# A change to a kernel

A Trainium2 kernel in Tile. Each change is traced through the code before it is run; then its result is given, and at the end why.

## The inputs

From the reference program:

~~~python
D_MODEL = 1024
BATCH = 1
SEQ = 512
DEPTH = 1
DEC_BATCH = 1
DEC_SEQ = 64
PAST_LEN = 128
CHUNK = 64
Q_BLOCK = 128
EPS = 1e-6
NEG = -1e30
D_MLSTM = D_MODEL
H_M = 4
DH_M = D_MLSTM // H_M
CONV_W = 4
H_A = 8
NOPE = 128
ROPE = 64
V_DIM = 128
Q_LORA = 384
KV_LORA = 256
D_ATT = H_A * V_DIM
ROPE_THETA = 10000.0
ATT_SCALE = (NOPE + ROPE) ** -0.5
SPLITS = (D_MLSTM, D_MLSTM, H_M, H_M, D_MLSTM, D_MLSTM, Q_LORA, KV_LORA, ROPE, D_ATT, D_MODEL, D_MODEL)
N_IN = D_MLSTM * 4 + H_M * 2 + Q_LORA + KV_LORA + ROPE + D_ATT + D_MODEL * 2
kernel_name = "mlstm_mla_gated_hybrid_stream_step"
_drawn_inputs = setup_inputs
def setup_inputs(seed: int = 0) -> dict:
    key = jax.random.key(seed)
    ks = jax.random.split(key, 32)
    f32 = jnp.float32
    def nrm(k, shape, scale):
        return jax.random.normal(k, shape, f32) * scale
    def gain(k, shape):
        return 1.0 + 0.02 * jax.random.normal(k, shape, f32)
    b_i = nrm(ks[0], (DEPTH, H_M), 0.1)
    b_f = jnp.linspace(3.0, 6.0, H_M, dtype=f32)[None, :] + nrm(ks[1], (DEPTH, H_M), 0.1)
    return {
        "x_prompt": nrm(ks[2], (BATCH, SEQ, D_MODEL), 1.0),
        "x_sample": nrm(ks[3], (DEC_BATCH, DEC_SEQ, D_MODEL), 1.0),
        "cache_ckv": nrm(ks[4], (DEPTH, DEC_BATCH, PAST_LEN, KV_LORA), 1.0),
        "cache_kr": nrm(ks[5], (DEPTH, DEC_BATCH, PAST_LEN, ROPE), 1.0),
        "state_conv": nrm(ks[6], (DEPTH, DEC_BATCH, CONV_W - 1, D_MLSTM), 1.0),
        "state_C": nrm(ks[7], (DEPTH, DEC_BATCH, H_M, DH_M, DH_M), 0.5),
        "state_n": nrm(ks[8], (DEPTH, DEC_BATCH, H_M, DH_M), 0.5),
        "state_m": nrm(ks[9], (DEPTH, DEC_BATCH, H_M), 1.0),
        "norm_g": gain(ks[10], (DEPTH, D_MODEL)),
        "w_in": nrm(ks[11], (DEPTH, D_MODEL, N_IN), D_MODEL ** -0.5),
        "b_if": jnp.concatenate([b_i, b_f], axis=-1),
        "conv_w": nrm(ks[12], (DEPTH, CONV_W, D_MLSTM), CONV_W ** -0.5),
        "conv_b": nrm(ks[13], (DEPTH, D_MLSTM), 0.02),
        "wq_m": nrm(ks[14], (DEPTH, H_M, DH_M, DH_M), DH_M ** -0.5),
        "wk_m": nrm(ks[15], (DEPTH, H_M, DH_M, DH_M), DH_M ** -0.5),
        "hnorm_g": gain(ks[16], (DEPTH, H_M, DH_M)),
        "qn_g": gain(ks[17], (DEPTH, Q_LORA)),
        "w_uq": nrm(ks[18], (DEPTH, Q_LORA, H_A * (NOPE + ROPE)), Q_LORA ** -0.5),
        "kvn_g": gain(ks[19], (DEPTH, KV_LORA)),
        "w_ukv": nrm(ks[20], (DEPTH, KV_LORA, H_A * (NOPE + V_DIM)), KV_LORA ** -0.5),
        "g_qn": gain(ks[21], (DEPTH, NOPE)),
        "g_qr": gain(ks[22], (DEPTH, ROPE)),
        "g_kn": gain(ks[23], (DEPTH, NOPE)),
        "g_kr": gain(ks[24], (DEPTH, ROPE)),
        "w_pm": nrm(ks[25], (DEPTH, D_MLSTM, D_MODEL), D_MLSTM ** -0.5),
        "w_pa": nrm(ks[26], (DEPTH, D_ATT, D_MODEL), D_ATT ** -0.5),
        "w_out": nrm(ks[27], (DEPTH, D_MODEL, D_MODEL), D_MODEL ** -0.5),
    }
def setup_inputs(seed=0):
    import zlib
    import numpy as np
    out = dict(_drawn_inputs(seed))
    spreads = {}
    factors = {'cache_kr': 3.616,
     'hnorm_g': 8.0,
     'qn_g': 8.0,
     'kvn_g': 2.88,
     'g_qn': 8.0,
     'g_qr': 8.0,
     'g_kn': 8.0}
    for name, (base, spread) in spreads.items():
        noise = np.random.default_rng([zlib.crc32(name.encode()), seed]).standard_normal(out[name].shape)
        drawn = base * np.exp(spread * noise) if base else spread * noise
        out[name] = __import__('jax').numpy.asarray(drawn.astype(out[name].dtype))
    for name, factor in factors.items():
        out[name] = (out[name] * factor).astype(out[name].dtype)
    return out
~~~

## The kernel

This version passes the check below. Parts that the changes do not touch are left out, as marked.

~~~python
from contextlib import ExitStack
import concourse.bass as bass
from concourse import mybir
from concourse._compat import with_exitstack
F32 = mybir.dt.float32
F32R = mybir.dt.float32r
BF16 = mybir.dt.bfloat16
AF = mybir.ActivationFunctionType
ALU = mybir.AluOpType
AX = mybir.AxisListType
P = 128
D = 1024
SEQ, DEC, PAST = 512, 64, 128
T = SEQ + DEC
TK = SEQ + PAST + DEC
TP = SEQ + P
H_M, DH = 4, 256
H_A, NOPE, ROPE, VD = 8, 128, 64, 128
QL, KL = 384, 256
QH = NOPE + ROPE
KB = D // P
EPS = 1e-6
NEG = -1e30
SCALE = float(QH) ** -0.5
HT = T // 2
START = "X0 A Q X1 C0 X2 B C1 S X3 X4 T0 L T1 T3 C3 C2 C4 T2 R T4 J"
PLAN = "G0 K0 Z0 H0 Z1 K1 H1 G2 G1 Z2 P0 H2 Z3 Z4 H3 G3 K2 P1 H4 G4 Z5 Z6 H5 G5 K3 Z7 P2 H6 H7 G6 G7 P3"
O_X, O_V, O_I, O_O, O_Z = 0, 1024, 2048, 2056, 3080
O_CQ, O_KV, O_ZA, O_GM, O_GA = 4104, 4488, 4808, 5832, 6856
TILES = [(0, 128), (128, 128), (256, 128), (384, 128), (512, 64)]
KTILES = [(0, 128), (128, 128), (256, 128), (384, 128), (512, 128), (640, 64)]
@with_exitstack
def layer(ctx: ExitStack, tc, A, O):
    nc = tc.nc
    act, dve, pool, pe, sp = nc.scalar, nc.vector, nc.gpsimd, nc.tensor, nc.sync
    PSUM = bass.MemoryType.PSUM
    def mkpool(es, name, bufs=1, **kw):
        return es.enter_context(tc.tile_pool(name=name, bufs=bufs, reuse_waits="tile", **kw))
# ... lines 39 to 47 left out
    def MM():
        return [pmm.tile([P, 512], F32, tag="mm", name="mm")[:, 0:HT] for _ in range(2)]
    def SA():
        return psa.tile([P, 512], F32, tag="sa", name="sa")
    def SK():
        return psk.tile([P, 512], F32, tag="sk", name="sk")
    HALVES = (slice(0, HT), slice(HT, T))
    ident = const.tile([P, P], F32, name="ident")
    sp.dma_start(ident, A["ident"])
    mhalf = const.tile([P, 8], F32, name="mhalf")
    dve.memset(mhalf, -0.5)
    def rsqrt_of(dst, ms, n):
        pool.tensor_tensor(dst, ms, mhalf[0:n, 0:dst.shape[-1]], op=ALU.pow)
    cols = const.tile([P, 82], F32, name="cols")
    gqn_c = const.tile([P, 1], F32, name="gqn_c")
    gkn_c = cols[:, 81:82]
    def load_cols(wp):
        rows = wp.tile([82, P], F32, name="rows")
        sp.dma_start(rows[0:24], A["state_conv"].rearrange("j (b p) -> (j b) p", p=P))
        sp.dma_start(rows[24:32], A["hnorm_g"].rearrange("h (e p) -> (h e) p", p=P))
        sp.dma_start(rows[32:64], A["conv_w"].rearrange("j (b p) -> (j b) p", p=P))
        sp.dma_start(rows[64:72], A["conv_b"].rearrange("o (b p) -> (o b) p", p=P))
        sp.dma_start(rows[72:80], A["state_n"].rearrange("h (e p) -> (h e) p", p=P))
        sp.dma_start(rows[80:81], A["g_qn"])
        sp.dma_start(rows[81:82], A["g_kn"])
        cps = SK()
        pe.transpose(cps[:, 0:82], rows, ident[0:82, 0:82])
        dve.tensor_copy(cols, cps[:, 0:82])
        dve.tensor_scalar(gqn_c, cols[:, 80:81], SCALE, None, ALU.mult)
    hhi = hpool.tile([P, KB, T], F32R, name="hhi")
    hlo = hpool.tile([P, KB, T], F32R, name="hlo")
    def split_of(hi, lo, src, eng=None):
        act.copy(hi, src)
        (eng or dve).tensor_tensor(lo, src, hi.bitcast(F32), op=ALU.subtract)
    def wload(srcs, nk, n, wp=None, unit=1024):
        wp = wp or wts
        shp = lambda t: t[:, 0:nk * n].rearrange("p (k c) -> p k c", k=nk)
        raw = shp(wts.tile([P, 6 * QH], F32, tag="raw", name="raw", bufs=2))
        o = 0
        for s in srcs:
            sp.dma_start(raw[:, o:o + s.shape[0] // P], s.rearrange("(k p) c -> p k c", p=P))
            o += s.shape[0] // P
        hi = shp(wp.tile([P, unit], F32R, tag="whi", name="whi", bufs=2))
        lo = shp(wp.tile([P, unit], F32R, tag="wlo", name="wlo", bufs=2))
        split_of(hi, lo, raw)
        return hi, lo
    def gemm_f(ps, w, x, nk, c0=0, k0=0):
        whi, wlo = w
        xhi, xlo = x
        trip = [(a, b, k) for a, b in ((whi, xhi), (whi, xlo), (wlo, xhi)) for k in range(nk)]
        for j, sl in enumerate(HALVES):
            for n, (a, b, k) in enumerate(trip):
                pe.matmul(ps[j], a[:, k0 + k, c0:c0 + P], b[:, k, sl], start=(n == 0), stop=(n == len(trip) - 1))
    def both(hs, ks):
        for i, x in enumerate((hhi, hlo)):
            pool.tensor_copy(hs[:, ks, i * DEC:(i + 1) * DEC], x[:, ks, SEQ:T].bitcast(F32))
    def gemm_s(out, ws, x, t0):
        trip = [(a[:, k], k0 + k) for k0, w in ws for a in w for k in range(a.shape[1])]
        for i, (a, k) in enumerate(trip):
            pe.matmul(out, x[:, k, t0:t0 + P], a, start=(i == 0), stop=(i == len(trip) - 1))
    def gemm_t(out, w, x, nk, t0, L, c0, n):
        whi, wlo = w
        xhi, xlo = x
        trip = [(a, b, k) for a, b in ((whi, xhi), (whi, xlo), (wlo, xhi)) for k in range(nk)]
        for i, (a, b, k) in enumerate(trip):
            pe.matmul(out, b[:, k, t0:t0 + L], a[:, k, c0:c0 + n],
                      start=(i == 0), stop=(i == len(trip) - 1))
    def fold(dst, ps):
        dve.tensor_copy(dst, ps[DEC:P])
        dve.tensor_tensor(dst, dst, ps[0:DEC], op=ALU.add)
    def fblock(wd, col, x):
        w = wload([wd[:, col:col + P]], KB, P)
        ps = MM()
        gemm_f(ps, w, x, KB)
        return ps
    hx = (hhi, hlo)
    acol = gp.tile([P, 5, 4], F32, name="acol")
    wst = gp.tile([P, 5, 4], F32, name="wst")
    emc = gp.tile([P, 5, 4], F32, name="emc")
    decB = gp.tile([P, 5, 4], F32, name="decB")
    gT = gp.tile([P, 2, 5, 4], F32, name="gT")
    dve.memset(gT[64:P, 0, 4], NEG)
    dve.memset(gT[64:P, 1, 4], 100.0)
    gscr = drm.tile([2, 20, P], F32, name="gscr")
    gmscr = drm.tile([KB, P, T], F32, name="gmscr")
    part = pp.tile([P, KB, T], F32, name="part")
    def gm_block(f, tg):
        z = fblock(A["w_in"], O_GM + f * P, hx)
        for j, sl in enumerate(HALVES):
            act.activation(tg[:, sl], z[j], AF.Tanh, scale=0.5)
        sp.dma_start(gmscr[f], tg)
    mla_es = ctx.enter_context(ExitStack())
    mp = mkpool(mla_es, "mla", side="right")
    cqhi = mp.tile([P, 3, T + DEC], F32R, name="cqhi")
    cqlo = mp.tile([P, 3, SEQ], F32R, name="cqlo")
    ckhi = mp.tile([P, 2, TK + DEC], F32R, name="ckhi")
    cklo = mp.tile([P, 2, TK - DEC], F32R, name="cklo")
    krhi = mp.tile([P, TK], F32R, name="krhi")
    krlo = mp.tile([P, TK], F32R, name="krlo")
    cgq = mp.tile([P, 5, ROPE], F32, name="cgq")
    sgq = mp.tile([P, 5, ROPE], F32, name="sgq")
    with ExitStack() as es:
        s0 = mkpool(es, "start0", side="right")
        s1 = mkpool(es, "start", side="right")
        sw = mkpool(es, "startw", side="right")
        s2 = mkpool(es, "start2", side="right")
        nB = s0.tile([P, D], F32, tag="nB", name="nB", bufs=1)
        ones = s0.tile([P, P], F32, name="ones")
        dve.memset(ones, 1.0)
        small = {}
        for name, n in (("qn_g", QL), ("kvn_g", KL), ("g_kr", ROPE), ("g_qr", ROPE), ("b_if", 8)):
            small[name] = s0.tile([P, n], F32, name=name + "_b")
        wrm = s2.tile([P, P], BF16, name="wrm")
        dve.memset(wrm, 0.0)
        wps = SK()
        for _ in range(60):
            pe.matmul(wps[:, 0:P], wrm, wrm, start=True, stop=True)
        cos2 = s2.tile([P, 5, ROPE], F32, name="cos2")
        sin2 = s2.tile([P, 5, ROPE], F32, name="sin2")
        cgk = s2.tile([P, 5, ROPE], F32, name="cgk")
        sgk = s2.tile([P, 5, ROPE], F32, name="sgk")
        gq = s2.tile([P, ROPE], F32, name="gq")
        def load_small():
            for name in list(small)[1:]:
                sp.dma_start(small[name], A[name].rearrange("o d -> (o d)").partition_broadcast(P))
            for tb, src in ((cos2, A["cos2"]), (sin2, A["sin2"])):
                sp.dma_start(tb, src)
            pool.tensor_scalar(gq, small["g_qr"], SCALE, None, ALU.mult)
            for cg, sg, g in ((cgk, sgk, small["g_kr"]), (cgq, sgq, gq)):
                pool.tensor_tensor(cg, cos2, g.unsqueeze(1).broadcast_to([P, 5, ROPE]), op=ALU.mult)
                for a, b in ((0, 32), (32, 0)):
                    pool.tensor_tensor(sg[:, :, a:a + 32], sin2[:, :, a:a + 32],
                                       g[:, b:b + 32].unsqueeze(1).broadcast_to([P, 5, 32]), op=ALU.mult)
        NKV = KL + ROPE
        wB = [sw.tile([P, KB, NKV + 8], F32R, name=f"wB{i}") for i in range(2)]
        wA = [sw.tile([P, KB, QL], F32R, name=f"wA{i}") for i in range(2)]
        hs = s2.tile([P, KB, P], F32R, name="hs")
        rif = s2.tile([P, KB, 8], F32, name="rif")
        def load_a():
            for k0 in range(0, KB, 2):
                raw = (part.rearrange("p f t -> p (f t)")[:, k0 * QL:(k0 + 2) * QL].rearrange("p (k c) -> p k c", k=2) if k0 < 6
                       else s1.tile([P, 2, QL], F32, tag="rawA", name="rawA", bufs=2))
                sp.dma_start(raw, A["w_in"][k0 * P:(k0 + 2) * P, O_CQ:O_CQ + QL].rearrange("(k p) c -> p k c", p=P))
                split_of(wA[0][:, k0:k0 + 2], wA[1][:, k0:k0 + 2], raw)
        def load_b():
            sp.dma_start(rif, A["w_in"][:, O_I:O_I + 8].rearrange("(k p) c -> p k c", p=P))
            split_of(wB[0][:, :, NKV:], wB[1][:, :, NKV:], rif)
            for k0 in range(0, KB, 2):
                raw = s1.tile([P, 2, QL], F32, tag="rawA", name="rawA", bufs=2)
                rv = raw[:, :, 0:NKV]
                sp.dma_start(rv, A["w_in"][k0 * P:(k0 + 2) * P, O_KV:O_KV + NKV].rearrange("(k p) c -> p k c", p=P))
                split_of(wB[0][:, k0:k0 + 2, 0:NKV], wB[1][:, k0:k0 + 2, 0:NKV], rv)
        def rope_t(dst, xr, cg, sg, n, L, eng):
            t = s2.tile([P, ROPE], F32, tag="rt", name="rt", bufs=2)
            eng.tensor_tensor(t[0:L, 0:32], xr[0:L, 32:64], sg[0:L, n, 0:32], op=ALU.mult)
            eng.tensor_tensor(t[0:L, 32:64], xr[0:L, 0:32], sg[0:L, n, 32:64], op=ALU.mult)
            eng.tensor_tensor(dst, xr[0:L], cg[0:L, n], op=ALU.mult)
            eng.tensor_tensor(dst, dst, t[0:L], op=ALU.add)
        def x_tile(n):
            t0, L = TILES[n]
            xt = s1.tile([P, D], F32, tag="xt", name="xt", bufs=3)
            sp.dma_start(xt[0:L], A["x_prompt"][t0:t0 + L] if n < 4 else A["x_sample"])
            if n == 0:
                sp.dma_start(nB, A["norm_g"].rearrange("o d -> (o d)").partition_broadcast(P))
            st = s1.tile([P, 8], F32, tag="st", name="st", bufs=3)
            xs = s1.tile([P, D], F32, tag="xs", name="xs", bufs=1)
            act.activation(xs[0:L], xt[0:L], AF.Square, scale=D ** -0.5, accum_out=st[0:L, 0:1])
            dve.tensor_scalar(st[0:L, 1:2], st[0:L, 0:1], EPS, None, ALU.add)
            rsqrt_of(st[0:L, 2:3], st[0:L, 1:2], L)
            dve.scalar_tensor_tensor(xs[0:L], xt[0:L], st[0:L, 2:3], nB[0:L], ALU.mult, ALU.mult)
            for q in range(2):
                ps = SA()
                for k in range(4):
                    kk = 4 * q + k
                    pe.transpose(ps[:, k * P:(k + 1) * P], xs[:, kk * P:(kk + 1) * P], ident)
                pv = ps.rearrange("p (k t) -> p k t", k=4)[:, :, 0:L]
                qk = slice(4 * q, 4 * q + 4)
# ... lines 225 to 227 left out
        def cq_tile(n):
            t0, L = TILES[n]
            ps = SK()
            cq = ps[0:L, 0:QL]
            cqn = s2.tile([P, QL], F32, tag="cqn", name="cqn", bufs=2)
            if n < 4:
                gemm_t(cq, wA, hx, KB, t0, L, 0, QL)
            else:
                gemm_s(ps[:, 0:QL], [(0, wA)], hs, 0)
                cq = cqn[0:L]
                fold(cq, ps[:, 0:QL])
            sq = s2.tile([P, QL], F32, tag="sq", name="sq", bufs=1)
            s4 = s2.tile([P, 2], F32, tag="s4", name="s4", bufs=2)
            act.activation(sq[0:L], cq, AF.Square, scale=QL ** -0.5, accum_out=s4[0:L, 0:1])
            dve.tensor_scalar(s4[0:L, 1:2], s4[0:L, 0:1], EPS, None, ALU.add)
            rsqrt_of(s4[0:L, 1:2], s4[0:L, 1:2], L)
            dve.scalar_tensor_tensor(cqn[0:L], cq, s4[0:L, 1:2], small["qn_g"][0:L], ALU.mult, ALU.mult)
            ps = SA()
            for k in range(3):
                pe.transpose(ps[:, k * P:(k + 1) * P], cqn[:, k * P:(k + 1) * P], ident)
            pv = ps.rearrange("p (k t) -> p k t", k=4)[:, 0:3, 0:L]
            split_of(cqhi[:, :, t0:t0 + L], cqlo[:, :, t0:t0 + L] if n < 4 else cqhi[:, :, T:], pv)
        def ck_tile(n):
            t0, L = TILES[n]
            ps = SK()
            if n < 4:
                gemm_t(ps[0:L, 0:NKV + 8], wB, hx, KB, t0, L, 0, NKV + 8)
            else:
                gemm_s(ps[:, 0:NKV + 8], [(0, wB)], hs, 0)
                pn = s2.tile([P, QL], F32, tag="cqn", name="cqn", bufs=2)
                fold(pn[0:L, 0:NKV + 8], ps[:, 0:NKV + 8])
                ps = pn
            ck, kr = ps[0:L, 0:KL], ps[0:L, KL:NKV]
            sq = s2.tile([P, QL], F32, tag="sq", name="sq", bufs=1)
            s4 = s2.tile([P, 4], F32, tag="s5", name="s5", bufs=2)
            act.activation(sq[0:L, 0:KL], ck, AF.Square, scale=KL ** -0.5, accum_out=s4[0:L, 0:1])
            act.activation(sq[0:L, 0:ROPE], kr, AF.Square, scale=ROPE ** -0.5, accum_out=s4[0:L, 1:2])
            dve.tensor_scalar(s4[0:L, 2:4], s4[0:L, 0:2], EPS, None, ALU.add)
            rsqrt_of(s4[0:L, 2:4], s4[0:L, 2:4], L)
            ckn = s2.tile([P, KL], F32, tag="ckn", name="ckn", bufs=2)
            dve.scalar_tensor_tensor(ckn[0:L], ck, s4[0:L, 2:3], small["kvn_g"][0:L], ALU.mult, ALU.mult)
            krn = s2.tile([P, ROPE], F32, tag="krn", name="krn", bufs=2)
            dve.tensor_scalar(krn[0:L], kr, s4[0:L, 3:4], None, ALU.mult)
            dve.tensor_tensor(gT[0:L, :, n], ps[0:L, NKV:NKV + 8].rearrange("p (a b) -> p a b", a=2),
                              small["b_if"][0:L].rearrange("p (a b) -> p a b", a=2), op=ALU.add)
            kro = s2.tile([P, 2, ROPE], F32, tag="kro", name="kro", bufs=2)
            rope_t(kro[0:L, 0], krn, cgk, sgk, n, L, pool)
# ... lines 275 to 282 left out
        def latent(ckn, kro, kt0, L):
            ps = SA()
            for k in range(2):
                pe.transpose(ps[:, k * P:(k + 1) * P], ckn[:, k * P:(k + 1) * P], ident)
            pe.transpose(ps[:, 2 * P:3 * P], kro.rearrange("p a b -> p (a b)"), ident)
            pv = ps.rearrange("p (k t) -> p k t", k=4)[:, 0:2, 0:L]
            split_of(ckhi[:, :, kt0:kt0 + L], cklo[:, :, kt0:kt0 + L] if L == P else ckhi[:, :, TK:], pv)
            split_of(krhi[:, kt0:kt0 + L], krlo[:, kt0:kt0 + L], ps[:, 2 * P:2 * P + L])
        def gates():
            gw = s0.tile([P, D], F32, tag="nB", name="gwork", bufs=1)
            g = gw[:, 7 * P:7 * P + 120].rearrange("p (a b) -> p a b", a=6)
            def gt(i):
                return g[:, i].rearrange("p (t h) -> p t h", t=5)
# ... lines 296 to 312 left out
            for q in range(2):
                pe.transpose(ps[0:20, q * P:(q + 1) * P], gT[:, q].rearrange("p t h -> p (t h)"), ident)
            dve.tensor_copy(gr[:, 2:4], ps[0:20, 0:2 * P].rearrange("p (a b) -> p a b", a=2))
            dve.tensor_tensor_scan(bb, ones[0:20], nM, 0.0, ALU.mult, ALU.add)
            dve.tensor_tensor(aa, lm, bb, op=ALU.subtract)
            dve.tensor_tensor_scan(lm, aa, aa, -3.0e38, ALU.max, ALU.max)
            ps = SA()
            pe.transpose(ps[0:1, 0:20], bb[:, P - 1:P], ident[0:20, 0:20])
            pe.transpose(ps[0:1, 32:52], lm[:, P - 1:P], ident[0:20, 0:20])
            rw = gp.tile([1, 6, 20], F32, name="mrows")
            bl, ml, m0, mx, mo, de = (rw[:, i] for i in range(6))
            dve.tensor_copy(bl, ps[0:1, 0:20])
            dve.tensor_copy(ml, ps[0:1, 32:52])
            dve.memset(m0[:, 0:4], 0.0)
            sp.dma_start(m0[:, 16:20], A["state_m"])
            for c in range(5):
                s = slice(4 * c, 4 * c + 4)
# ... lines 330 to 336 left out
            ps = SA()
            pe.matmul(ps[:, 0:20], ones[0:1], de, start=True, stop=True)
            pe.transpose(ps[0:20, 32:33], m0, ident[0:1, 0:1])
            pe.transpose(ps[0:20, 34:35], mx, ident[0:1, 0:1])
            mc = gw[0:20, 7 * P + 120:7 * P + 122]
            act.activation(decB.rearrange("p t h -> p (t h)"), ps[:, 0:20], AF.Exp)
# ... lines 343 to 349 left out
            ps = SA()
            for q, srow in enumerate((aa, ast, nm)):
                pe.transpose(ps[:, 20 * q:20 * q + 20], srow, ident[0:20, 0:20])
            pv = ps[:, 0:60].rearrange("p (q t h) -> p q t h", q=3, t=5)
            dve.tensor_copy(acol, pv[:, 0])
            act.activation(wst, pv[:, 1], AF.Exp)
            act.activation(emc, pv[:, 2], AF.Exp)
        def past():
            pk = s2.tile([P, KL], F32, tag="ckn", name="ckn", bufs=2)
            sp.dma_start(pk, A["cache_ckv"])
            pr = s2.tile([P, 2, ROPE], F32, tag="kro", name="kro", bufs=2)
            for a in range(2):
                sp.dma_start(pr[:, a], A["cache_kr"])
            latent(pk, pr, SEQ, PAST)
        def load_q():
            sp.dma_start(small["qn_g"], A["qn_g"].rearrange("o d -> (o d)").partition_broadcast(P))
        steps = {"Q": load_q, "X": x_tile, "A": load_a, "S": load_small, "B": load_b, "L": lambda: load_cols(s2), "C": cq_tile,
                 "T": ck_tile, "R": past, "J": gates,
                 "G": lambda f: gm_block(f, s1.tile([P, D], F32, tag="xt", name="tg", bufs=3)[:, 0:T])}
        for tok in START.split():
            steps[tok[0]](*(int(a) for a in tok[1:]))
    with ExitStack() as es:
        hap = mkpool(es, "ha", side="right")
# ... lines 373 to 376 left out
        def q_tile(wq, n, qT, qrT):
            t0, L = TILES[n]
            ps = SK()
            qs = ap.tile([P, 2, QH], F32, tag="qs", name="qs", bufs=2)
            pv = ps[:, 0:2 * QH].rearrange("p (h c) -> p h c", h=2)
# ... lines 382 to 387 left out
            r4 = ap.tile([P, 4], F32, tag="r4", name="r4", bufs=3)
            sq = ap.tile([P, NOPE], F32, tag="sq", name="sq", bufs=1)
            for hh in range(2):
                act.activation(sq[0:L], qs[0:L, hh, 0:NOPE], AF.Square, scale=NOPE ** -0.5, accum_out=r4[0:L, hh:hh + 1])
                act.activation(sq[0:L, 0:ROPE], qs[0:L, hh, NOPE:], AF.Square, scale=ROPE ** -0.5, accum_out=r4[0:L, 2 + hh:3 + hh])
            dve.tensor_scalar(r4[0:L], r4[0:L], EPS, None, ALU.add)
            rsqrt_of(r4[0:L], r4[0:L], L)
            qr = ap.tile([P, 2, ROPE], F32, tag="qr", name="qr", bufs=1)
# ... lines 396 to 399 left out
            t = ap.tile([P, 2, ROPE], F32, tag="rt", name="rt", bufs=1)
            for a, b in ((0, 32), (32, 0)):
                pool.tensor_tensor(t[0:L, :, a:a + 32], xr[0:L, :, b:b + 32],
                                   sgq[0:L, n, a:a + 32].unsqueeze(1).broadcast_to([L, 2, 32]), op=ALU.mult)
            pool.tensor_tensor(qr[0:L], xr[0:L], cgq[0:L, n].unsqueeze(1).broadcast_to([L, 2, ROPE]), op=ALU.mult)
            pool.tensor_tensor(qr[0:L], qr[0:L], t[0:L], op=ALU.add)
            q2 = ap.tile([P, 2, 2, ROPE], F32R, tag="q2", name="q2", bufs=1)
            dve.tensor_copy(q2[0:L, :, 0], qr[0:L])
            dve.tensor_tensor(q2[0:L, :, 1], qr[0:L], q2[0:L, :, 0].bitcast(F32), op=ALU.subtract)
            yield
            ps2 = SK()
            for hh in range(2):
                pe.transpose(ps2[:, hh * P:(hh + 1) * P], qs[:, hh, 0:NOPE], ident)
                pe.transpose(ps2[:, (2 + hh) * P:(3 + hh) * P], q2[:, hh].rearrange("p s c -> p (s c)").bitcast(F32), ident)
            for hh in range(2):
                act.activation(qT[hh][:, t0:t0 + L], ps2[:, hh * P:hh * P + L], AF.Copy, scale=gqn_c)
            dve.tensor_copy(qrT[:, :, t0:t0 + L], ps2.rearrange("p (k t) -> p k t", k=4)[:, 2:4, 0:L])
            yield
        def k_tile(wk, n, kT, v):
            t0, L = KTILES[n]
            ps = SK()
            pv = ps.rearrange("p (h c) -> p h c", h=2)
            kn = ap.tile([P, 2, NOPE], F32, tag="kn", name="kn", bufs=2)
# ... lines 423 to 430 left out
            r2 = ap.tile([P, 2], F32, tag="r2", name="r2", bufs=3)
            sq = ap.tile([P, NOPE], F32, tag="sq", name="sq", bufs=1)
# ... lines 433 to 438 left out
            yield
            ps2 = SK()
            for hh in range(2):
                pe.transpose(ps2[:, hh * P:(hh + 1) * P], kn[:, hh], ident)
            for hh in range(2):
                act.activation(kT[hh][:, t0:t0 + L], ps2[:, hh * P:hh * P + L], AF.Copy, scale=gkn_c)
            yield
        pt5 = aq.tile([P, 2 * P], F32, name="pt5")
        pool.memset(pt5[:, PAST + DEC:2 * P], 0.0)
        def soft(ps, L, n, pt=None):
            pt = aq.tile([P, n], F32, tag=f"P{n}", name=f"P{n}", bufs=1) if pt is None else pt
            sc = ap.tile([P, 4], F32, tag="sc", name="sc", bufs=4)
            dve.tensor_reduce(sc[0:L, 0:1], ps, AX.X, ALU.max, negate=True)
            act.activation(pt[0:L, 0:n], ps, AF.Exp, bias=sc[0:L, 0:1], accum_out=sc[0:L, 1:2])
            dve.reciprocal(sc[0:L, 2:3], sc[0:L, 1:2])
            dve.tensor_scalar(pt[0:L, 0:n], pt[0:L, 0:n], sc[0:L, 2:3], 0.5, ALU.mult, ALU.mult)
            return pt
        def z_block(h):
            z = fblock(A["w_in"], O_ZA + h * P, hx)
            za = aq.tile([P, T], F32, tag="za", name="za", bufs=2)
            for j, sl in enumerate(HALVES):
                act.activation(za[:, sl], z[j], AF.Tanh, scale=0.5)
                dve.scalar_tensor_tensor(za[:, sl], za[:, sl], 1.0, z[j], ALU.add, ALU.mult)
            return za
        def head(hh, qT, qrT, kT, v, za, ha):
            pts = []
            for i in range(4):
                n, q0 = P * (i + 1), P * i
                ps = SA()
                pe.matmul(ps[:, 0:n], qT[hh][:, q0:q0 + P], kT[hh][:, 0:n], start=True, stop=False)
                for kr in (krhi, krlo):
                    pe.matmul(ps[:, 0:n], qrT[:, hh, q0:q0 + P], kr[:, 0:n], start=False, stop=(kr is krlo))
# ... lines 471 to 473 left out
            nk = PAST + DEC
            pe.matmul(ps[:, 0:nk], qT[hh][:, SEQ:TP], kT[hh][:, SEQ:TK], start=True, stop=False)
            for kr in (krhi, krlo):
                pe.matmul(ps[:, 0:nk], qrT[:, hh, SEQ:TP], kr[:, SEQ:TK], start=False, stop=(kr is krlo))
            soft(ps[:, 0:nk], P, nk, pt5[:, 0:nk])
            pT = aq.tile([P, 10 * P], F32, tag="pT", name="pT", bufs=1)
# ... lines 480 to 492 left out
            pTs = aq.tile([P, 2, DEC], F32, tag="pTs", name="pTs", bufs=1)
# ... lines 494 to 503 left out
        def kq(p):
            qT = [aq.tile([P, TP], F32, tag="qT", name="qT", bufs=4) for _ in range(2)]
            qrT = aq.tile([P, 2, TP], F32R, tag="qrT", name="qrT", bufs=2)
# ... lines 507 to 509 left out
            kT = [ak.tile([P, TK], F32, tag="kT", name="kT", bufs=4) for _ in range(2)]
            v = ak.tile([P, 6, 2, VD], F32, tag="v", name="v", bufs=2)
# ... lines 512 to 523 left out
        def proj_a(p, ha):
            for c in range(2):
                w = wload([A["w_pa"][2 * P * p:2 * P * (p + 1), 512 * c:512 * (c + 1)]], 2, 512)
                for e in range(4):
                    f = 4 * c + e
                    ps = MM()
                    gemm_f(ps, w, ha, 2, c0=e * P)
                    for j, sl in enumerate(HALVES):
                        if p == 0:
                            act.copy(part[:, f, sl], ps[j])
                        else:
                            dve.tensor_tensor(part[:, f, sl], part[:, f, sl], ps[j], op=ALU.add)
        tens, zas, has = {}, {}, {}
        for tok in PLAN.split():
# ... lines 538 to 540 left out
            elif kind == "G":
                gm_block(i, aq.tile([P, T], F32, tag="tg", name="tg", bufs=1))
            elif kind == "Z":
                zas[i] = z_block(i)
            elif kind == "H":
                if i % 2 == 0:
                    has[i // 2] = [hap.tile([P, 2, T], F32R, tag=f"ha{k}", name=f"ha{k}", bufs=1) for k in range(2)]
# ... lines 548 to 551 left out
    def ga_block(f, wp):
        tg = wp.tile([P, T], F32, tag="tg", name="tg", bufs=1)
        z = fblock(A["w_in"], O_GA + f * P, hx)
        for j, sl in enumerate(HALVES):
            act.activation(tg[:, sl], z[j], AF.Tanh, scale=0.5)
        dve.scalar_tensor_tensor(part[:, f], tg, 1.0, part[:, f], ALU.add, ALU.mult)
    NP = 3 + T + 3
    DV = DH + 2
    with ExitStack() as es:
        lp = mkpool(es, "mlstm", side="right")
        hmp = mkpool(es, "hm", side="right")
        hmhi = hmp.tile([P, KB, T], F32R, name="hmhi")
        hmlo = hmp.tile([P, KB, T], F32R, name="hmlo")
        mask = lp.tile([P, P], F32, name="mask")
        pool.memset(mask, 0.0)
        pool.affine_select(mask, mask, pattern=[[1, P]], compare_op=ALU.is_ge, fill=NEG, base=0, channel_multiplier=-1)
        stash = lp.tile([P, 2, 3, KB], F32, name="stash")
        nstash = lp.tile([P, 2, H_M, 2], F32, name="nstash")
# ... lines 570 to 572 left out
        def conv_block(b, uhi, ulo, e):
            ps = fblock(A["w_in"], O_X + b * P, hx)
            xp = lp.tile([P, NP], F32, tag="xp", name="xp", bufs=1)
# ... lines 576 to 582 left out
            W = NP - 3
            acc = lp.tile([P, W], F32, tag="acc", name="acc", bufs=2)
# ... lines 585 to 587 left out
            th = lp.tile([P, W], F32, tag="th", name="th", bufs=1)
# ... lines 589 to 592 left out
        def v_block(b, va, e):
            ps = fblock(A["w_in"], O_V + b * P, hx)
            vf = lp.tile([P, TP], F32, tag="vf", name="vf", bufs=1)
# ... lines 596 to 606 left out
        def gate_block(b, gate, e):
            ps = fblock(A["w_in"], O_O + b * P, hx)
            to = lp.tile([P, T], F32, tag="to", name="to", bufs=1)
            for j, sl in enumerate(HALVES):
                act.activation(to[:, sl], ps[j], AF.Tanh, scale=0.5)
            ps = fblock(A["w_in"], O_Z + b * P, hx)
            tz = lp.tile([P, T], F32, tag="tz", name="tz", bufs=1)
            for j, sl in enumerate(HALVES):
                act.activation(tz[:, sl], ps[j], AF.Tanh, scale=0.5)
                dve.scalar_tensor_tensor(tz[:, sl], tz[:, sl], 1.0, ps[j], ALU.add, ALU.mult)
            dve.scalar_tensor_tensor(gate[:, e], to, 1.0, tz, ALU.add, ALU.mult)
        def mhead(h):
            uhi = lp.tile([P, 2, T], F32R, tag="uhi", name="uhi", bufs=1)
            ulo = lp.tile([P, 2, T], F32R, tag="ulo", name="ulo", bufs=1)
            for e in range(2):
                conv_block(2 * h + e, uhi, ulo, e)
            gate = lp.tile([P, 2, T], F32, tag="gate", name="gate", bufs=2)
            for e in range(2):
                gate_block(2 * h + e, gate, e)
            hgB = lp.tile([P, DH], F32, tag="hgB", name="hgB", bufs=2)
            sp.dma_start(hgB, A["hnorm_g"][h].partition_broadcast(P))
            pool.tensor_scalar(hgB, hgB, 0.25, None, ALU.mult)
            va = [lp.tile([P, 5, DV], F32R, tag=f"va{i}", name=f"va{i}", bufs=1) for i in range(2)]
# ... lines 630 to 635 left out
            qf = lp.tile([P, 2, TP], F32, tag="qf", name="qf", bufs=1)
            kf = lp.tile([P, 2, TP], F32, tag="kf", name="kf", bufs=1)
# ... lines 638 to 646 left out
            E = lp.tile([P, 5, P], F32, tag="E", name="E", bufs=1)
            wi = lp.tile([P, 5, P], F32, tag="wi", name="wi", bufs=1)
            sp.dma_start(E, gs[0, h].partition_broadcast(P))
            sp.dma_start(wi, gs[1, h].partition_broadcast(P))
            for c in range(5):
                dve.scalar_tensor_tensor(E[:, c], E[:, c], acol[:, c, h:h + 1], mask, ALU.add, ALU.add)
            act.activation(E, E, AF.Exp)
            tm = lp.tile([P, 2, T], F32, tag="tm", name="tm", bufs=1)
            Chl = [lp.tile([P, 2, DV], F32R, tag=f"C{i}", name=f"C{i}", bufs=1) for i in range(2)]
            C = {}
            def three(out, a, b, first, last):
                for i, (x, y) in enumerate(((a[0], b[0]), (a[0], b[1]), (a[1], b[0]))):
                    pe.matmul(out, x, y, start=(first and i == 0), stop=(last and i == 2))
            for c in (4, 0, 1, 2, 3):
# ... lines 661 to 663 left out
                if c in (0, 4):
                    C[s] = lp.tile([P, 2, DV], F32, tag="Cf", name="Cf", bufs=2)
# ... lines 666 to 670 left out
                if inter:
                    split_of(Chl[0], Chl[1], Cc)
                ps = SK()
                for e in range(2):
                    pe.matmul(ps[0:L, 0:L], kf[:, e, t0:t0 + L], qf[:, e, t0:t0 + L], start=(e == 0), stop=(e == 1))
                SE = lp.tile([P, P], F32, tag="SE", name="SE", bufs=2)
                dve.tensor_tensor(SE[0:L, 0:L], ps[0:L, 0:L], E[0:L, c, 0:L], op=ALU.mult)
                SEs = [lp.tile([P, P], F32R, tag=f"SE{i}", name=f"SE{i}", bufs=2) for i in range(2)]
                split_of(SEs[0][0:L, 0:L], SEs[1][0:L, 0:L], SE[0:L, 0:L])
                if inter:
                    qi = lp.tile([P, 2, P], F32, tag="qi", name="qi", bufs=1)
                    pool.tensor_tensor(qi[:, :, 0:L], qf[:, :, t0:t0 + L],
                                       wi[:, c, 0:L].unsqueeze(1).broadcast_to([P, 2, L]), op=ALU.mult)
                    qis = [lp.tile([P, 2, P], F32R, tag=f"qi{i}", name=f"qi{i}", bufs=1) for i in range(2)]
                    split_of(qis[0][:, :, 0:L], qis[1][:, :, 0:L], qi[:, :, 0:L], pool)
                ps = SK()
                for e in range(2):
                    pe.transpose(ps[0:L, e * P:(e + 1) * P], kf[:, e, t0:t0 + L], ident)
                kw = [lp.tile([P, DH], F32R, tag=f"kw{i}", name=f"kw{i}", bufs=2 - i) for i in range(2)]
                ws = wst[0:L, c, h:h + 1]
                act.activation(kw[0][0:L], ps[0:L, 0:DH], AF.Copy, scale=ws)
                dve.scalar_tensor_tensor(kw[1][0:L], ps[0:L, 0:DH], ws, kw[0][0:L].bitcast(F32), ALU.mult, ALU.subtract)
                nd = SA()
                three(nd[0:L, 0:DV], [x[0:L, 0:L] for x in SEs], [x[0:L, c] for x in va], True, not inter)
                if inter:
                    for e in range(2):
                        three(nd[0:L, 0:DV], [x[:, e, 0:L] for x in qis], [x[:, e] for x in Chl], False, e == 1)
                for e in range(2):
                    dc = SK()
                    three(dc[:, 0:DV], [x[0:L, e * P:(e + 1) * P] for x in kw], [x[0:L, c] for x in va], True, True)
                    if inter:
                        dve.scalar_tensor_tensor(Cc[:, e], Cc[:, e], decB[:, c, h:h + 1], dc[:, 0:DV], ALU.mult, ALU.add)
                    else:
                        dve.tensor_copy(Cc[:, e], dc[:, 0:DV])
                sc = lp.tile([P, 8], F32, tag="sc", name="sc", bufs=3)
                hn = lp.tile([P, DH], F32, tag="hn", name="hn", bufs=2)
# ... lines 707 to 715 left out
                for e in range(2):
                    pe.transpose(ps[:, e * P:e * P + L], hn[0:L, e * P:(e + 1) * P], ident[0:L, 0:L])
                n = TILES[c][1]
                dve.tensor_tensor(tm[:, :, t0:t0 + n], ps.rearrange("p (k t) -> p k t", k=4)[:, 0:2, 0:n],
                                  gate[:, :, t0:t0 + n], op=ALU.mult)
            for s, dst in ((0, Cp), (1, Cs)):
                sp.dma_start(dst[h], C[s][:, :, 0:DH])
                dve.tensor_copy(nstash[:, s, h], C[s][:, :, DH])
            split_of(hmhi[:, 2 * h:2 * h + 2], hmlo[:, 2 * h:2 * h + 2], tm)
# ... lines 725 to 728 left out
        for f in range(1, KB):
            ga_block(f, lp)
        ps = SK()
        pe.transpose(ps[0:48, 0:P], stash.rearrange("p s j b -> p (s j b)"), ident)
        pe.transpose(ps[0:16, P:2 * P], nstash.rearrange("p s h e -> p (s h e)"), ident)
        orow = lp.tile([48, P], F32, name="orow")
        nrow = lp.tile([16, P], F32, name="nrow")
# ... lines 736 to 740 left out
        hs = lp.tile([P, 2 * T], F32R, tag="uhi", name="hs", bufs=1)[:, 0:KB * P].rearrange("p (k t) -> p k t", k=KB)
        for f in range(KB):
            tg = lp.tile([P, NP if f % 3 == 0 else NP - 3], F32, tag=("xp", "th", "acc")[f % 3], name="tgm", bufs=2 if f % 3 == 2 else 1)[:, 0:T]
            sp.dma_start(tg, gmscr[f])
            ps = fblock(A["w_pm"], f * P, (hmhi, hmlo))
            mt = lp.tile([P, 5, P], F32, tag="E" if f % 2 else "wi", name="mt", bufs=1).rearrange("p a b -> p (a b)")[:, 0:T]
            for j, sl in enumerate(HALVES):
                dve.scalar_tensor_tensor(mt[:, sl], tg[:, sl], 1.0, ps[j], ALU.add, ALU.mult)
            dve.tensor_tensor(mt, mt, part[:, f], op=ALU.add)
            split_of(hhi[:, f], hlo[:, f], mt)
            both(hs, slice(f, f + 1))
        NB = 256
        for nb in range(D // NB):
            cs = slice(nb * NB, (nb + 1) * NB)
            w = [wload([A["w_out"][0:512, cs]], 4, NB)]
            raw = lp.tile([P, 4, NB], F32, tag="gate", name="wraw", bufs=2)
            sp.dma_start(raw, A["w_out"][512:D, cs].rearrange("(k p) c -> p k c", p=P))
            hi = lp.tile([P, 4, NB], F32R, tag=("qf", "kf")[nb % 2], name="whi2", bufs=1)
            lo = lp.tile([P, 4, NB], F32R, tag=("tm", "ulo")[nb % 2], name="wlo2", bufs=1)
            split_of(hi, lo, raw)
            w.append((hi, lo))
            for n, (t0, L) in enumerate(TILES):
                xt = lp.tile([P, NB], F32, tag="kw0", name="xr", bufs=2)
                src = A["x_prompt"][t0:t0 + L] if n < 4 else A["x_sample"]
                dst = O["y_p"][t0:t0 + L] if n < 4 else O["y_s"]
                sp.dma_start(xt[0:L], src[:, cs])
                ps = SK() if n % 2 else SA()
                y = lp.tile([P, NB], F32, tag="hn", name="y", bufs=2)
                if n == 4:
                    gemm_s(ps[:, 0:NB], [(0, w[0]), (4, w[1])], hs, 0)
                    dve.scalar_tensor_tensor(xt[0:L], ps[DEC:P, 0:NB], 0.5, xt[0:L], ALU.mult, ALU.add)
                else:
                    trip = [(x, u, i, k) for u in range(2) for x, i in ((hhi, 0), (hhi, 1), (hlo, 0)) for k in range(4)]
                    for q, (x, u, i, k) in enumerate(trip):
                        pe.matmul(ps[0:L, 0:NB], x[:, 4 * u + k, t0:t0 + L], w[u][i][:, k], start=(q == 0), stop=(q == len(trip) - 1))
                dve.scalar_tensor_tensor(y[0:L], ps[0:L, 0:NB], 0.5, xt[0:L], ALU.mult, ALU.add)
                sp.dma_start(dst[:, cs], y[0:L])
_IN = {
    "x_prompt": (512, 1024), "x_sample": (64, 1024), "cache_ckv": (128, 256), "cache_kr": (128, 64),
    "state_conv": (3, 1024), "state_C": (1024, 256), "state_n": (4, 256), "state_m": (1, 4),
    "norm_g": (1, 1024), "w_in": (1024, 7880), "b_if": (1, 8), "conv_w": (4, 1024), "conv_b": (1, 1024),
    "wq_m": (4, 256, 256), "wk_m": (4, 256, 256), "hnorm_g": (4, 256), "qn_g": (1, 384), "w_uq": (384, 1536),
    "kvn_g": (1, 256), "w_ukv": (256, 2048), "g_qn": (1, 128), "g_qr": (1, 64), "g_kn": (1, 128), "g_kr": (1, 64),
    "w_pm": (1024, 1024), "w_pa": (1024, 1024), "w_out": (1024, 1024),
}
_OUT = [
    ("y_p", (512, 1024), (1, 512, 1024)), ("y_s", (64, 1024), (1, 64, 1024)),
    ("ckv_p", (512, 256), (1, 1, 512, 256)), ("kr_p", (512, 64), (1, 1, 512, 64)),
    ("conv_p", (3, 1024), (1, 1, 3, 1024)), ("C_p", (1024, 256), (1, 1, 4, 256, 256)),
# ... lines 790 to 794 left out
def kernel(**inputs):
    import numpy as np
    import concourse.bacc as _bacc
    import concourse.tile as _tile
    from concourse.bass_utils import run_bass_kernel_spmd as _run
    nc = _bacc.Bacc("TRN2", target_bir_lowering=False, num_devices=1, dynamic_dma_scratch_size=1024)
    arrays, A, O = {}, {}, {}
    def add(name, a):
        arrays["in_" + name] = a
        A[name] = nc.dram_tensor("in_" + name, a.shape, F32, kind="ExternalInput").ap()
    for name, shape in _IN.items():
        add(name, np.ascontiguousarray(inputs[name]).reshape(shape))
    half = ROPE // 2
    inv = np.power(np.float32(10000.0), -np.arange(half, dtype=np.float32) / np.float32(half)).astype(np.float32)
    pos = np.concatenate([np.arange(SEQ), PAST + np.arange(P)]).astype(np.float32)
    ang = pos[:, None] * inv[None, :]
    cos, sin = np.cos(ang).astype(np.float32), np.sin(ang).astype(np.float32)
    lay = lambda a: np.ascontiguousarray(a.reshape(5, P, ROPE).transpose(1, 0, 2))
    add("cos2", lay(np.concatenate([cos, cos], axis=1)))
    add("sin2", lay(np.concatenate([-sin, sin], axis=1)))
    add("ident", np.eye(P, dtype=np.float32))
    for name, shape, _ in _OUT:
        O[name] = nc.dram_tensor("out_" + name, shape, F32, kind="ExternalOutput").ap()
    with _tile.TileContext(nc, schedule_with_timeline_sim=True) as tc:
        layer(tc, A, O)
    r = _run(nc, [arrays], core_ids=[0])
    return tuple(r.results[0]["out_" + name].reshape(full) for name, _, full in _OUT)
~~~

## The check

Each version is built for the chip and then run in the instruction-level simulator with its race detector on. The run must end, and the outputs must be finite and agree with the reference within bounds. A version can fail by a data race, a semaphore race, a deadlock, NaN or inf, wrong values, a read of memory that it has not written, or a refusal by the build. The simulator fills memory that was never written with NaN and refuses most reads of bytes that still belong to an earlier tile. Tile gives a tile its slot at its first write; tiles of one tag take their slots in the order in which the code first writes them, while other ready work may be reordered; a deadlock over slots is found when the kernel is built. The race detector takes semaphore waits and drains, with what follows from them, as order. Queue order serves between TensorE's matmuls and transposes, except in the row-tile case below; on another engine it does not order a compute instruction's write after an earlier compute instruction's read, whatever the distance. It also counts as data races, when nothing orders them, two engines on one PSUM bank and 32-partition quadrant, reads included; two matmuls from different row tiles of one tiling mode into one bank and quadrant; and two Pool instructions in which different Q7 cores both read or both write the same 16 partitions, the cores being counted from each operand's start partition. A wait on an engine's compute instruction covers its earlier compute instructions. Most reads of SBUF or PSUM bytes last written under another tensor's name are refused, padding included.

## Change 1, to the kernel above

~~~diff
--- before.py
+++ after.py
@@ -19,11 +19,12 @@
 QL, KL = 384, 256
 QH = NOPE + ROPE
 KB = D // P
+NVEC = D + QL + KL + 2 * ROPE + 8
 EPS = 1e-6
 NEG = -1e30
 SCALE = float(QH) ** -0.5
 HT = T // 2
-START = "X0 A Q X1 C0 X2 B C1 S X3 X4 T0 L T1 T3 C3 C2 C4 T2 R T4 J"
+START = "X0 A X1 V C0 X2 B C1 X3 X4 S T0 L T1 T3 C3 C2 C4 T2 R T4 J"
 PLAN = "G0 K0 Z0 H0 Z1 K1 H1 G2 G1 Z2 P0 H2 Z3 Z4 H3 G3 K2 P1 H4 G4 Z5 Z6 H5 G5 K3 Z7 P2 H6 H7 G6 G7 P3"
 O_X, O_V, O_I, O_O, O_Z = 0, 1024, 2048, 2056, 3080
 O_CQ, O_KV, O_ZA, O_GM, O_GA = 4104, 4488, 4808, 5832, 6856
@@ -63,13 +64,7 @@
     gkn_c = cols[:, 81:82]
     def load_cols(wp):
         rows = wp.tile([82, P], F32, name="rows")
-        sp.dma_start(rows[0:24], A["state_conv"].rearrange("j (b p) -> (j b) p", p=P))
-        sp.dma_start(rows[24:32], A["hnorm_g"].rearrange("h (e p) -> (h e) p", p=P))
-        sp.dma_start(rows[32:64], A["conv_w"].rearrange("j (b p) -> (j b) p", p=P))
-        sp.dma_start(rows[64:72], A["conv_b"].rearrange("o (b p) -> (o b) p", p=P))
-        sp.dma_start(rows[72:80], A["state_n"].rearrange("h (e p) -> (h e) p", p=P))
-        sp.dma_start(rows[80:81], A["g_qn"])
-        sp.dma_start(rows[81:82], A["g_kn"])
+        sp.dma_start(rows, A["rows"])
         cps = SK()
         pe.transpose(cps[:, 0:82], rows, ident[0:82, 0:82])
         dve.tensor_copy(cols, cps[:, 0:82])
@@ -154,24 +149,25 @@
         nB = s0.tile([P, D], F32, tag="nB", name="nB", bufs=1)
         ones = s0.tile([P, P], F32, name="ones")
         dve.memset(ones, 1.0)
-        small = {}
+        smallB = s0.tile([P, NVEC - D], F32, name="smallB")
+        small, o = {}, 0
         for name, n in (("qn_g", QL), ("kvn_g", KL), ("g_kr", ROPE), ("g_qr", ROPE), ("b_if", 8)):
-            small[name] = s0.tile([P, n], F32, name=name + "_b")
+            small[name] = smallB[:, o:o + n]
+            o += n
+        def load_vec():
+            sp.dma_start(smallB, A["vec"][:, D:].rearrange("o d -> (o d)").partition_broadcast(P))
         wrm = s2.tile([P, P], BF16, name="wrm")
         dve.memset(wrm, 0.0)
         wps = SK()
         for _ in range(60):
             pe.matmul(wps[:, 0:P], wrm, wrm, start=True, stop=True)
-        cos2 = s2.tile([P, 5, ROPE], F32, name="cos2")
-        sin2 = s2.tile([P, 5, ROPE], F32, name="sin2")
+        cs2 = s2.tile([P, 2, 5, ROPE], F32, name="cs2")
+        cos2, sin2 = cs2[:, 0], cs2[:, 1]
         cgk = s2.tile([P, 5, ROPE], F32, name="cgk")
         sgk = s2.tile([P, 5, ROPE], F32, name="sgk")
         gq = s2.tile([P, ROPE], F32, name="gq")
         def load_small():
-            for name in list(small)[1:]:
-                sp.dma_start(small[name], A[name].rearrange("o d -> (o d)").partition_broadcast(P))
-            for tb, src in ((cos2, A["cos2"]), (sin2, A["sin2"])):
-                sp.dma_start(tb, src)
+            sp.dma_start(cs2, A["cs2"])
             pool.tensor_scalar(gq, small["g_qr"], SCALE, None, ALU.mult)
             for cg, sg, g in ((cgk, sgk, small["g_kr"]), (cgq, sgq, gq)):
                 pool.tensor_tensor(cg, cos2, g.unsqueeze(1).broadcast_to([P, 5, ROPE]), op=ALU.mult)
@@ -208,7 +204,7 @@
             xt = s1.tile([P, D], F32, tag="xt", name="xt", bufs=3)
             sp.dma_start(xt[0:L], A["x_prompt"][t0:t0 + L] if n < 4 else A["x_sample"])
             if n == 0:
-                sp.dma_start(nB, A["norm_g"].rearrange("o d -> (o d)").partition_broadcast(P))
+                sp.dma_start(nB, A["vec"][:, 0:D].rearrange("o d -> (o d)").partition_broadcast(P))
             st = s1.tile([P, 8], F32, tag="st", name="st", bufs=3)
             xs = s1.tile([P, D], F32, tag="xs", name="xs", bufs=1)
             act.activation(xs[0:L], xt[0:L], AF.Square, scale=D ** -0.5, accum_out=st[0:L, 0:1])
@@ -361,9 +357,7 @@
             for a in range(2):
                 sp.dma_start(pr[:, a], A["cache_kr"])
             latent(pk, pr, SEQ, PAST)
-        def load_q():
-            sp.dma_start(small["qn_g"], A["qn_g"].rearrange("o d -> (o d)").partition_broadcast(P))
-        steps = {"Q": load_q, "X": x_tile, "A": load_a, "S": load_small, "B": load_b, "L": lambda: load_cols(s2), "C": cq_tile,
+        steps = {"V": load_vec, "X": x_tile, "A": load_a, "S": load_small, "B": load_b, "L": lambda: load_cols(s2), "C": cq_tile,
                  "T": ck_tile, "R": past, "J": gates,
                  "G": lambda f: gm_block(f, s1.tile([P, D], F32, tag="xt", name="tg", bufs=3)[:, 0:T])}
         for tok in START.split():
@@ -759,7 +753,8 @@
             lo = lp.tile([P, 4, NB], F32R, tag=("tm", "ulo")[nb % 2], name="wlo2", bufs=1)
             split_of(hi, lo, raw)
             w.append((hi, lo))
-            for n, (t0, L) in enumerate(TILES):
+            for n in (4, 0, 1, 2, 3):
+                t0, L = TILES[n]
                 xt = lp.tile([P, NB], F32, tag="kw0", name="xr", bufs=2)
                 src = A["x_prompt"][t0:t0 + L] if n < 4 else A["x_sample"]
                 dst = O["y_p"][t0:t0 + L] if n < 4 else O["y_s"]
@@ -777,10 +772,10 @@
                 sp.dma_start(dst[:, cs], y[0:L])
 _IN = {
     "x_prompt": (512, 1024), "x_sample": (64, 1024), "cache_ckv": (128, 256), "cache_kr": (128, 64),
-    "state_conv": (3, 1024), "state_C": (1024, 256), "state_n": (4, 256), "state_m": (1, 4),
-    "norm_g": (1, 1024), "w_in": (1024, 7880), "b_if": (1, 8), "conv_w": (4, 1024), "conv_b": (1, 1024),
-    "wq_m": (4, 256, 256), "wk_m": (4, 256, 256), "hnorm_g": (4, 256), "qn_g": (1, 384), "w_uq": (384, 1536),
-    "kvn_g": (1, 256), "w_ukv": (256, 2048), "g_qn": (1, 128), "g_qr": (1, 64), "g_kn": (1, 128), "g_kr": (1, 64),
+    "state_C": (1024, 256), "state_m": (1, 4),
+    "w_in": (1024, 7880),
+    "wq_m": (4, 256, 256), "wk_m": (4, 256, 256), "hnorm_g": (4, 256), "w_uq": (384, 1536),
+    "w_ukv": (256, 2048),
     "w_pm": (1024, 1024), "w_pa": (1024, 1024), "w_out": (1024, 1024),
 }
 _OUT = [
@@ -810,8 +805,10 @@
     ang = pos[:, None] * inv[None, :]
     cos, sin = np.cos(ang).astype(np.float32), np.sin(ang).astype(np.float32)
     lay = lambda a: np.ascontiguousarray(a.reshape(5, P, ROPE).transpose(1, 0, 2))
-    add("cos2", lay(np.concatenate([cos, cos], axis=1)))
-    add("sin2", lay(np.concatenate([-sin, sin], axis=1)))
+    add("cs2", np.stack([lay(np.concatenate([cos, cos], axis=1)), lay(np.concatenate([-sin, sin], axis=1))], axis=1))
+    given = lambda names: [np.asarray(inputs[name]) for name in names]
+    add("rows", np.concatenate([a.reshape(-1, P) for a in given(("state_conv", "hnorm_g", "conv_w", "conv_b", "state_n", "g_qn", "g_kn"))]))
+    add("vec", np.concatenate([a.reshape(1, -1) for a in given(("norm_g", "qn_g", "kvn_g", "g_kr", "g_qr", "b_if"))], axis=1))
     add("ident", np.eye(P, dtype=np.float32))
     for name, shape, _ in _OUT:
         O[name] = nc.dram_tensor("out_" + name, shape, F32, kind="ExternalOutput").ap()
~~~

### Trace

1. The diff, hunk by hunk.
- `NVEC` is a new constant. `START` drops `Q`, adds `V` after `X1`, and moves `S` from before `X3` to after `X4`.
- `load_cols`: seven DMAs into `rows` [82,128] become one from `A["rows"]`.
- Five tiles behind `small` become slices of `smallB` in `s0`. `load_vec` fills it.
- `cos2` and `sin2` become halves of `cs2` [128,2,5,64] in `s2`, filled by one DMA.
- `nB` is loaded from `A["vec"][:, 0:D]`.
- `load_q` and its step entry go; `V` is added.
- The final loop visits tiles in order 4,0,1,2,3, touching tags `kw0` and `hn`, and `SA`/`SK` banks.
- `_IN` loses ten vectors. The host adds `cs2`, `rows` and `vec` in place of `cos2` and `sin2`.

2. Does `NVEC` match the packed vector? `D + QL + KL + 2 * ROPE + 8` = 1024+384+256+128+8 = 1800. The host concatenates `norm_g` 1024, `qn_g` 384, `kvn_g` 256, `g_kr` 64, `g_qr` 64 and `b_if` 8, also 1800. The DMA source `[:, D:]` has 776 elements, and `smallB` is `NVEC - D` = 776 wide. The sizes agree.

3. Do the slices name the right values? The loop runs `qn_g` 0:384, `kvn_g` 384:640, `g_kr` 640:704, `g_qr` 704:768, `b_if` 768:776. The host order after `norm_g` is the same, `g_kr` before `g_qr`. All arrays come from float32 draws; the factors on `qn_g`, `kvn_g` and `g_qr` are followed by `.astype(out[name].dtype)`, so the concatenation stays float32, matching the declared `F32`.

4. Is each slice written before its first read? The order is `X0 A X1 V C0`. The first reader is `C0` with `small["qn_g"][0:L]`, after `V`. `load_small` reads `small["g_qr"]` and `small["g_kr"]` at `S`, also after `V`. `ck_tile` reads `small["kvn_g"]` and `small["b_if"]` from `T0` on. `X0` and `X1` use `nB`, filled inside `X0` under `if n == 0` before the `scalar_tensor_tensor`. The DMA to `smallB` is a traced write, so readers on VectorE and GpSimd get a semaphore wait. There is one write only, covering 128 partitions by 776 columns, so no later write can race a reader.

5. Does the later `S` leave a reader early? `cgk` and `sgk` are first read by `rope_t` in `T0`, after `S`. `cgq` and `sgq` are read in `q_tile`, much later. `C0`, `C1`, `X3` and `X4` use none of them in the printed lines. A few x_tile and ck_tile lines are left out, but the visible tail of `START` puts `S` ahead of every `T`. The gates at `J` read `gT`, not the tables.

6. Does moving `S` form a slot cycle? `load_small` takes no PSUM and no rotating tag: `cs2`, `cgk`, `sgk` and `gq` are single untagged tiles. Its one DMA waits for nothing it produces. On the sync queue, `X3` reuses the `xt` slot of `X0` (`bufs=3`), whose readers need only `nB` and earlier work, not `smallB` or `cs2`. `V` stands before `X2` and needs no slot to be freed. No wait points backward.

7. Is the table layout kept? `lay` gives (128,5,64), and `np.stack(..., axis=1)` gives (128,2,5,64), the shape of `cs2`. Index 0 holds cos and index 1 holds [-sin, sin], as `cos2, sin2 = cs2[:, 0], cs2[:, 1]` expects. `sin2[:, :, a:a + 32]` is a [128,5,32] view, starting at partition 0 like the other Pool operands of `load_small`, so the Q7 core split agrees between these instructions. Inputs stay in SBUF, which GpSimd can reach.

8. Do the packed rows line up? Host rows: `state_conv` 3·1024/128 = 24, `hnorm_g` 8, `conv_w` 32, `conv_b` 8, `state_n` 8, `g_qn` 1, `g_kn` 1, total 82. Their starts are 0, 24, 32, 64, 72, 80, 81, identical to the removed destinations. Flattening (j, b·128+p) row-major yields row j·8+b, the old `(j b) p`. `cols[:, 80:81]` is still `g_qn` and column 81 `g_kn`. The single DMA writes all 82 partitions before the transpose. 82 has a largest divisor up to 16 of 2, so few DMA engines carry it; that costs time only, and the full increment of 16 still means landed data.

9. Is a sliced row legal to flatten? `A["vec"][:, D:].rearrange("o d -> (o d)")` views shape [1,776] with row step 1800. Merging a size-1 axis has no ambiguity in address: element d sits at 1024+d. Whether the builder insists on step 1800 equalling 776 for a size-1 axis is not shown by any printed line, and the Trainium skill does not say. Mathematically the merge is valid; a small build risk remains. `A["vec"][:, 0:D]` is the same case.

10. Are removed inputs still used? Printed uses of `A["norm_g"]`, `A["qn_g"]`, `A["cos2"]`, `A["state_conv"]`, `A["conv_w"]`, `A["conv_b"]`, `A["state_n"]` and `A["g_qn"]` were all in the changed hunks. `A["hnorm_g"]` is still read in `mhead`, and `_IN` keeps it. `A["state_m"]` is kept for `gates`. Left-out lines of mhead and conv_block cannot be checked; `cols` exists to supply them.

11. Space: the five tiles held 1536+1024+256+256+32 = 3104 bytes per partition, and `smallB` is 776·4 = 3104. `cs2` is 2560 bytes, twice 1280. There is no growth.

12. Final loop, first trip nb=0, n=4: t0=512, L=64. `xt[0:64]` is loaded from `x_sample`; `ps` is `SA` as 4 % 2 = 0. `gemm_s` covers `hs[:, 0..7, 0:128]` with 16 matmuls, start on i=0 and stop on i=15, writing all 128 partitions. `hs` was filled for every f by `both(hs, slice(f, f + 1))` before the nb loop, so reading it on the first trip is covered by each matmul's dependency on the Pool copies that filled the block it reads. Then `xt` gets `0.5 * ps[64:128] + xt`, and `y` adds `0.5 * ps[0:64]`. The instruction with PSUM at partition 64 has one SBUF tensor input, so the Vector hang condition needing two SBUF inputs in different quadrants is not met.

13. Next trips: n=0 takes `SA`, n=1 `SK`, n=2 `SA`, n=3 `SK`. Crossing 4 to 0 uses `SA` twice in a row, and each `ps` is read by its own `y` instruction before anything later depends on it, so even a single slot would only serialise. `xt` (`kw0`) and `y` (`hn`) rotate over two slots; n=0 writes all 128 partitions of its `xt` by DMA before the read, so the 64 partitions left unwritten at n=4 are never consumed. At nb=3, n=3 ends the loop with rows 384:512. `dst` and `src` follow n, so each output slice is written once.

14. Does the reorder disturb weights? `w` is loaded before the n loop: `w[0]` via `wload`, `w[1]` in tags `qf`/`kf` and `tm`/`ulo`. The n=4 trip reads both, `a.shape[1]` = 4 for each, so x indices are 0..3 and 4..7. The release of these slots waits for all readers, whichever n is last.

15. Weighing: every packed offset, shape and ordering closed. The riskiest new access is the read of `small["qn_g"]` in `C0`, closed by `V` standing before `C0` in `START` and by the 776-column DMA. What remains is the size-1 axis merge on a sliced row and unseen uses of removed inputs, both build-time possibilities without evidence. The forecast is that this version passes.

Verdict before the run: it passes the check (chance of passing: 90 in 100).

### Result

The version passed the check. It also gave the right result on a Trainium2 chip.

## Why change 1 passed

A near version read memory that it had not written, or went out of bounds:

~~~text
RuntimeError: Attempt to read data for sbuf tensor nB_121 (id: 26) accessed memory that's uninitialized
~~~

From that version to this one:

~~~diff
--- before.py
+++ after.py
@@ -25,5 +25,5 @@
 SCALE = float(QH) ** -0.5
 HT = T // 2
-START = "X0 V X1 A C0 C1 B X2 S T0 X3 T1 X4 L C2 T2 C3 T3 C4 T4 R J"
+START = "X0 A X1 V C0 X2 B C1 X3 X4 S T0 L T1 T3 C3 C2 C4 T2 R T4 J"
 PLAN = "G0 K0 Z0 H0 Z1 K1 H1 G2 G1 Z2 P0 H2 Z3 Z4 H3 G3 K2 P1 H4 G4 Z5 Z6 H5 G5 K3 Z7 P2 H6 H7 G6 G7 P3"
 O_X, O_V, O_I, O_O, O_Z = 0, 1024, 2048, 2056, 3080
@@ -55,4 +55,5 @@
     HALVES = (slice(0, HT), slice(HT, T))
     ident = const.tile([P, P], F32, name="ident")
+    sp.dma_start(ident, A["ident"])
     mhalf = const.tile([P, 8], F32, name="mhalf")
     dve.memset(mhalf, -0.5)
@@ -154,17 +155,10 @@
             small[name] = smallB[:, o:o + n]
             o += n
-        vec = s2.tile([1, NVEC], F32, name="vec")
         def load_vec():
-            sp.dma_start(vec, A["vec"])
-            sp.dma_start(ident, A["ident"])
-            for o, n, dst in ((0, 512, nB[:, 0:512]), (512, 512, nB[:, 512:D]), (D, 512, smallB[:, 0:512]),
-                              (D + 512, NVEC - D - 512, smallB[:, 512:])):
-                ps = SK()
-                pe.matmul(ps[:, 0:n], ones[0:1], vec[:, o:o + n], start=True, stop=True)
-                dve.tensor_copy(dst, ps[:, 0:n])
+            sp.dma_start(smallB, A["vec"][:, D:].rearrange("o d -> (o d)").partition_broadcast(P))
         wrm = s2.tile([P, P], BF16, name="wrm")
         dve.memset(wrm, 0.0)
         wps = SK()
-        for _ in range(24):
+        for _ in range(60):
             pe.matmul(wps[:, 0:P], wrm, wrm, start=True, stop=True)
         cs2 = s2.tile([P, 2, 5, ROPE], F32, name="cs2")
@@ -210,4 +204,6 @@
             xt = s1.tile([P, D], F32, tag="xt", name="xt", bufs=3)
             sp.dma_start(xt[0:L], A["x_prompt"][t0:t0 + L] if n < 4 else A["x_sample"])
+            if n == 0:
+                sp.dma_start(nB, A["vec"][:, 0:D].rearrange("o d -> (o d)").partition_broadcast(P))
             st = s1.tile([P, 8], F32, tag="st", name="st", bufs=3)
             xs = s1.tile([P, D], F32, tag="xs", name="xs", bufs=1)
@@ -758,5 +754,6 @@
             split_of(hi, lo, raw)
             w.append((hi, lo))
-            for n, (t0, L) in enumerate(TILES):
+            for n in (4, 0, 1, 2, 3):
+                t0, L = TILES[n]
                 xt = lp.tile([P, NB], F32, tag="kw0", name="xr", bufs=2)
                 src = A["x_prompt"][t0:t0 + L] if n < 4 else A["x_sample"]
~~~

The easiest break is the packed broadcast vectors arriving after their first reader. `X0` is the first token. Its `dve.scalar_tensor_tensor(xs[0:L], xt[0:L], st[0:L, 2:3], nB[0:L], ALU.mult, ALU.mult)` reads `nB`, while `V` stands three tokens later, after `A` and `X1`. The passing version keeps `nB` out of `load_vec`: under `if n == 0`, `x_tile` itself issues `sp.dma_start(nB, A["vec"][:, 0:D]...)` ahead of that read. `load_vec` fills only `smallB`, first read in `C0` as `small["qn_g"]`.

The near version had no DMA to `nB` in `x_tile`. Its `load_vec` wrote `nB` by matmul and `dve.tensor_copy(dst, ps[:, 0:n])`, and its `START` began "X0 V", so the read in `X0` was traced before any write. The message names `nB_121` as uninitialized, which fits that reader.

The rule comes from the check and the code: a read must follow, in the traced code, the write that fills it. Dependency tracking orders a read after an earlier traced write, and cannot supply one traced later.

The packing also holds: 1024 + 776 = 1800 elements in `vec`, in the slice order of `small`, and 82 rows in `rows`. The run on the chip gave the right result as well.

The trace in hindsight. The forecast was right. Step 4 decided it: it places the `nB` load inside `X0` before the `scalar_tensor_tensor`, and `V` before `C0`. Step 15 ranks the `qn_g` read as riskiest, although the near version failed on `nB`.

Step 1 is false in "`_IN` loses ten vectors": twelve entries go, namely `state_conv`, `state_n`, `norm_g`, `b_if`, `conv_w`, `conv_b`, `qn_g`, `kvn_g`, `g_qn`, `g_qr`, `g_kn` and `g_kr`. The other counts hold: 1800, 776, 82 rows, 3104 and 2560 bytes, 16 matmuls.

The pass settles step 9's doubt, since the merge on the sliced row builds, and step 10's, since no left-out line needs a removed input. Steps 5 and 10 leaned partly on left-out lines.

To carry over. When separate vector loads are packed into one load step of a token-ordered plan, find each destination's first reader in the plan and check that its write is traced before it; a vector needed by the first token must be loaded inside that token or ahead of it.
